# A change to a kernel

A Trainium2 kernel in raw Bass. Each change is traced through the code before it is run; then its result is given, and at the end why.

## The inputs

From the reference program:

~~~python
D_MODEL = 1024
BATCH = 1
SEQ = 512
DEPTH = 1
N_HEADS_A = 8
HEAD_DIM = 64
WIDTH_A = N_HEADS_A * HEAD_DIM
IDX_HEADS = 8
IDX_DIM = 64
TOPK_MAX = 256
N_HEADS_B = 8
WIDTH_B = N_HEADS_B * HEAD_DIM
N_BUCKETS = 32
MAX_DISTANCE = 128
PEER_HEADS = 8
N_KEYS = 128
N_EXPERTS = N_KEYS * N_KEYS
PEER_QDIM = 256
PEER_HALF = PEER_QDIM // 2
PEER_TOPK = 16
Q_BLOCK = 128
TOK_CHUNK = 128
EPS = 1e-6
IN_SPLIT_SIZES = (WIDTH_A, WIDTH_A, WIDTH_A,
                  IDX_HEADS * IDX_DIM, IDX_DIM, IDX_HEADS,
                  WIDTH_B, WIDTH_B, WIDTH_B,
                  D_MODEL, D_MODEL)
IN_WIDTH = 3 * WIDTH_A + IDX_HEADS * IDX_DIM + IDX_DIM + IDX_HEADS + 3 * WIDTH_B + 2 * D_MODEL
CHUNK = 64
N_META = 16
D_MIX = D_MODEL
D_ATTN = D_MIX // 2
N_HEADS = D_ATTN // HEAD_DIM
D_POOL = D_MIX - D_ATTN
POOL_WINDOWS = (2, 4, 8, 16)
N_POOL_GROUPS = len(POOL_WINDOWS)
POOL_GROUP_DIM = D_POOL // N_POOL_GROUPS
D_IN = 3 * D_ATTN + N_HEADS + D_POOL
def setup_inputs(seed=0):
    out = dict(first_inputs(seed))
    for name, value in second_inputs(seed + 1).items():
        if name != "x":
            out[name + "_2"] = value
    return out
def setup_inputs(seed=0):
    import zlib
    import numpy as np
    out = dict(_drawn_inputs(seed))
    spreads = {}
    factors = {'b_ada': 5.187,
     'norm1_g': 4.415,
     'norm2_g': 3.623,
     'rel_bias': 3.854,
     'q_norm_w_2': 6.209,
     'k_norm_w_2': 8.0}
    for name, (base, spread) in spreads.items():
        noise = np.random.default_rng([zlib.crc32(name.encode()), seed]).standard_normal(out[name].shape)
        drawn = base * np.exp(spread * noise) if base else spread * noise
        out[name] = __import__('jax').numpy.asarray(drawn.astype(out[name].dtype))
    for name, factor in factors.items():
        out[name] = (out[name] * factor).astype(out[name].dtype)
    return out
~~~

## The kernel

This version passes the check below. Parts that the changes do not touch are left out, as marked.

~~~python
import concourse.bass as bass
from concourse import mybir
from contextlib import ExitStack, contextmanager
P = 128
D = 1024
KT = D // P
T = 512
TT = T // P
META = 16
L2 = META + T
NH, DH = 8, 64
HP = NH // 2
TOPK = 128
BUCKETS = 32
REL = T + P - 1
PH, NK, PK = 8, 128, 16
ADA = 6 * D // P
# ... lines 18 to 21 left out
HIGHS = 2
SLOT = 8
ADA_SLOTS, ADA_FIRST = 6, 16
ADA_ORDER = [*range(8, 16), *range(8), *range(16, ADA)]
HEADS = TT * PH
FIRST, EARLY, LEAD = 1, 5, 6
PARTS, BEST_PART = 12, 7
# ... lines 29 to 35 stand in the diff
B_IN, B_V, B_POOL, B_OUT, B_UP, B_DOWN, BLOCK = 0, 12, 16, 17, 25, 69, 93
GROUPS = [(512 * g, min(512, FF * P - 512 * g)) for g in range(-(-FF * P // 512))]
UPS, DOWNS = 2 * FF, FF
LAST = FIRST_BLOCK + BLOCK + B_UP
TILES = FIRST_BLOCK + BLOCK + UPS + DOWNS
RING_TILES = LAST + UPS + DOWNS
V_QK, V_KI, V_WI, V_PROJ, V_OUT = 0, 20, 21, 22, 30
# ... lines 43 to 50 left out
LAST_ORDER = (0, 4, 12, 13, 14, 15, 1, 5, 2, 6, 3, 7, 8, 9, 10, 11, 16)
IN_ORDER = [tuple(range(12)), tuple(m for m in LAST_ORDER if m < 12)]
# ... lines 53 to 57 left out
def choose_plan():
    todo = [(c, p) for c in range(FIRST, HEADS) for p in range(PARTS)]
    at = [[] for _ in range(HEADS * PK)]
    for n in range(HEADS * PK):
        if n < PARTS // 2:
            at[n] += [todo.pop(0), todo.pop(0)]
        elif todo and (n // PK >= EARLY or n % PK < PARTS or n < PK + PARTS // 2):
            at[n].append(todo.pop(0))
    assert not todo
    return at
# ... lines 68 to 142 left out
def last_tiles():
    order = []
    for j, (_, width) in enumerate(GROUPS):
        per = D // width
        for up in range(2):
            order += [("gate up".split()[up], j, at, per) for at in range(KT // per)]
    return order + [("down", c, at, 2) for c in range(2) for at in range(FF // 2)]
LAST_TILES = last_tiles()
def last_tile(name, j, at=None):
    return max(i for i, t in enumerate(LAST_TILES) if t[0] == name and t[1] == j and at in (None, t[2]))
# ... lines 153 to 164 left out
        self.sem = sem
    def ready(self, n):
        return n + 1 + self.CREDIT
# ... lines 168 to 171 left out
        self.eng, self.sem, self.n, self.shift = eng, sem, 0, 0
# ... lines 173 to 185 left out
def program(nc, xT, metaT, cond, w_ada, small, onehot, rel_bias, w_stream, sub_keys, experts, outT, last_out):
# ... lines 187 to 191 left out
    with ctx:
        def sb(name, shape, dtype=f32):
            return ctx.enter_context(nc.sbuf_tensor(name, shape, dtype))
        place = {}
        def sb_placed(name, shape, dtype=f32):
            place[name] = -(-nc.sbuf_base // 32) * 32
            return sb(name, shape, dtype)
        def over(name, shape, other, dtype=f32r, start=0):
            return nc.alloc_sbuf_tensor_at(name, shape, dtype, offset=place[other] + 4 * start)
# ... lines 201 to 206 left out
        ring = sb_placed("ring", [P, SLOTS, D])
        ring_low = over("ring_low", [P, SLOTS, D], "ring")
        w_high = sb_placed("w_high", [P, HIGHS, D], f32r)
        vec = sb("vec", [P, SMALL])
        mod = sb("mod", [P, ADA])
# ... lines 212 to 242 left out
        def inside(a, at, *shape):
# ... lines 244 to 246 left out
            a = a[:, at:at + n]
# ... lines 248 to 252 left out
        qk = take(20, T)
        QI, KA, QA, KB, QB = 0, 4, 8, 12, 16
        ki = take(T)
# ... lines 256 to 258 left out
        gates = take(16, T)
# ... lines 260 to 262 left out
        logit = [sq[:, 0, 0:T], sq[:, 1, 0:T], take(T), take(T)]
        wi_rows = sq[0:NH, 0, 0:T]
        work = used[0]
        bias_rows = take(NH, T)
        y_low = [over("ya_low", [P, HP, T], "arena", start=work), over("yb_low", [P, HP, T], "arena", start=KB * T)]
        used[0] = work
        rel_row = take(2 * T)[0:NH, 0:REL]
        onehot_sb = take(1024)[0:BUCKETS, 0:REL]
        used[0] = 0
        y_high = [take_rounded("ya_high", HP, T), over("yb_high", [P, HP, T], "arena", start=QB * T)]
        merged_high = take_rounded("merged_high", KT, T)
        merged_low = over("merged_low", [P, KT, T], "arena", start=gates_at)
        used[0] = gates_at
        ada = take(ADA_SLOTS, D)
        v_high = take_rounded("v_high", 2, D)
        cvec = inside(arena, masks_at, D)
        used[0] = gates_at
        later = [None, inside(arena, used[0], 2, 2 * P), inside(arena, used[0] + 4 * P, 2, P)]
        relu = [take(T) for _ in range(2)]
        score = [None] + [take(P * (i + 1)) for i in range(1, TT)]
        az = [take(2, T - P * i) for i in range(TT)]
        early = {i: [None, None] for i in (3, 2)}
        for c in range(2):
            early[3][c], early[2][c] = take(2, P), take(2, 2 * P)
            assert c or used[0] <= gates_at + ADA_SLOTS * D
        late = {i: take(2, T - P * i) for i in (1, 0)}
        assert used[0] <= gates_at + 16 * T
# ... lines 290 to 294 left out
        h_tok = take(TT, D)
        rows_at = used[0]
        rows = take(SLOT, 2 * D)
        small_at = used[0]
        used[0] = h_tok_at + D
        keys = take(16, NK)
        qh = [take(T) for _ in range(2)]
        used[0] = small_at
        spare = over("spare", [P, 2 * D], "hn_high", f32)
        acc = spare[:].rearrange("p (a b) -> p a b", b=D)
# ... lines 305 to 329 left out
        tail_of_hn = nc.alloc_sbuf_tensor_at("hn_rest", [P, KT * L2 - 2 * D], f32, offset=place["hn_high"] + 8 * D)
        w_rest = nc.alloc_sbuf_tensor_at("w_rest", [P, 2 * D], f32, offset=place["w_high"])
# ... lines 332 to 335 left out
        v2_low = inside(arena, 8 * L2, 3, T)
        logs = inside(arena, 8 * L2 + 3 * T, WIDE[0])
        v2_late = inside(arena, h_tok_at, 2, T)
        square2 = inside(arena, h_tok_at + 2 * T, 3, WIDE[0])
# ... lines 340 to 353 left out
        last_high = over("last_high", [P, SLOTS, D], "arena", start=0)
# ... lines 355 to 360 left out
        assert 2 * (FF + KT) * PAIR + 1024 <= SLOT * 2 * D
        silu_rows = inside(tail_of_hn, 0, 2, 512)
        x_rows = inside(arena, h_tok_at, 2, D)
        out_rows = inside(arena, h_tok_at + 2 * D, 4, 512)
        psum = ctx.enter_context(nc.psum_tensor("psum", [P, 8 * 512], f32))
        def bank(b, width=512, start=0):
            return psum[:, b * 512 + start:b * 512 + start + width]
# ... lines 368 to 371 left out
        def wait_full(eng, g, *name):
            if g and name[0] in ("in", "v", "pool"):
                at = LAST_ORDER.index({"in": IN_ORDER[1][name[1]], "v": B_V + 3, "pool": B_POOL}[name[0]])
                eng.wait_ge(tile_done.sem, tile_done.ready(FIRST_BLOCK + BLOCK + at))
# ... lines 376 to 388 left out
        def z_both(step):
            i = TT - 1 - step % TT
            return psum[:, z_bank(step) * 512:(z_bank(step) + 2) * 512].rearrange("p (e c) -> p e c", e=2)[:, :, 0:T - P * i]
# ... lines 392 to 394 left out
        x_loaded, vec_loaded, meta_loaded, cond_loaded = (sem(n) for n in (
            "x_loaded", "vec_loaded", "meta_loaded", "cond_loaded"))
        onehot_loaded, rel_stored, bias_loaded, keys_loaded = (sem(n) for n in (
            "onehot_loaded", "rel_stored", "bias_loaded", "keys_loaded"))
        ada_ready = [sem(f"ada_ready{i}") for i in range(ADA_SLOTS)]
        rows_ready = [sem(f"rows_ready{i}") for i in range(SLOT)]
        out_stored = [sem(f"out_stored{a}") for a in range(2)]
        consts_done = sem("consts_done")
        cum_stored, cum_loaded = sem("cum_stored"), sem("cum_loaded")
        signals = {"pe": [], "act": [], "dve": [], "pool": []}
        def signal(engine, name):
            s = Signal(sem(name))
            signals[engine].append(s)
            return s
# ... lines 409 to 414 stand in the diff
        high_ready = signal("act", "high_ready")
        sq_ready = signal("act", "sq_ready")
        sq_used = signal("pe", "sq_used")
        root_ready = signal("act", "root_ready")
        hn_ready = signal("dve", "hn_ready")
        dense_dve = signal("dve", "dense_dve")
        dense_act = signal("act", "dense_act")
# ... lines 422 to 513 left out
        def _(sp_eng):
            eng = sp_eng
            def ada_load(n):
                if n >= ADA_SLOTS:
                    eng.wait_ge(ada_used.sem, ada_used.ready(n - ADA_SLOTS))
                eng.dma_start(ada[:, n % ADA_SLOTS, :], w_ada[ADA_ORDER[n]]).then_inc(ada_ready[n % ADA_SLOTS], 16)
# ... lines 520 to 530 left out
            eng.dma_start(cvec[:], cond.to_broadcast([P, D])).then_inc(cond_loaded, 16)
# ... lines 532 to 544 left out
            for n in range(ADA_FIRST, ADA_FIRST + ADA_SLOTS):
                ada_load(n)
            for m in range(FIRST_BLOCK - SLOTS - FIRST_BLOCK % SLOTS):
                refill(m + SLOTS)
                for n in range(ADA_FIRST + ADA_SLOTS + 2 * m, min(ADA_FIRST + ADA_SLOTS + 2 * m + 2, ADA)):
# ... lines 550 to 568 left out
        def _(pe):
            mm = nc.tensor.matmul
# ... lines 571 to 576 left out
            def part(a, *index):
                return tuple(half[index] for half in a)
            def product(out, a, b, start, stop):
                mm(out, a[0], b[0], start=start, stop=False)
                mm(out, a[0], b[1], start=False, stop=False)
                return mm(out, a[1], b[0], start=False, stop=stop)
            def mean_square(c, k):
                pe.wait_ge(sq_ready.sem, sq_ready.ready(SQ0[c] + k))
                mm(bank(3), mean_ones[:], sq[:, k % 2, META:], start=k == 0, stop=k == KT - 1)\
# ... lines 586 to 613 left out
            hn_parts = (hn_high, hn_low)
            pe.wait_ge(consts_done, 1)
            pe.wait_ge(onehot_loaded, 32)
            for a in range(2):
                w = min(512, REL - a * 512)
                last = mm(bank(4 + a, w)[0:NH, :], rel_sb[:], onehot_sb[:, a * 512:a * 512 + w], start=True, stop=True)
# ... lines 620 to 625 stand in the diff
                w = tile(S_QK, m)
                pe.wait_ge(dense_dve.sem, dense_dve.free(m, 2))
                dense(bank(m % 2), w, rhs).then_inc(tile_done.sem, 1)
            with pe.Fori(0, 4) as q:
                for j in range(4):
                    w = tile(S_QK + 4, j, q, 4)
# ... lines 632 to 639 left out
            def index_product(n):
# ... lines 641 to 643 left out
                mm(bank(4 + n % 2, P * (i + 1)), qk[r, QI + h // 2, i * P:(i + 1) * P],
# ... lines 645 to 661 left out
            for c in range(TT):
                last = mm(bank(6, NH, c * NH), wi_rows[:, c * P:(c + 1) * P], ident[0:NH, 0:NH], start=True, stop=True)
# ... lines 664 to 666 left out
            def z_product(out, q, e, i, start, stop):
                r = slice(64 * e, 64 * e + 64)
                return mm(out, qk[r, KB + q, i * P:(i + 1) * P], qk[r, QB + q, i * P:T], start=start, stop=stop)
            def z_pair(step):
# ... lines 671 to 673 left out
                for e in range(2):
                    z_product(bank(z_bank(step) + e, T - i * P), p, e, i, True, True).then_inc(z_done.sem, 1)
            def sums(step):
                p, i = step // TT, TT - 1 - step % TT
                pe.wait_ge(sp_gated.sem, sp_gated.ready(step))
                out = [bank(u_bank(step, e), T - i * P) for e in range(2)]
# ... lines 680 to 685 left out
                for e in range(2):
                    last = mm(out[e], neg_tri[:], sp_of(p, i)[:, e, :], start=False, stop=i == TT - 1)
                    if i < TT - 1:
                        last = mm(out[e][:, P:2 * P], neg_ones[:], sp_of(p, i + 1)[:, e, 0:P], start=False, stop=i == 2)
                    if i < 2:
                        last = mm(out[e][:, 2 * P:], neg_ones[:], later[i + 1][:, e, :], start=False, stop=True)
                    last.then_inc(u_done.sem, 1)
            def weighted(step):
# ... lines 694 to 697 left out
                for first, last in ((0, P), (P, T - i * P))[:1 + (i < TT - 1)]:
                    for e in range(2):
                        m = 2 * p + e
                        ins = mm(bank(7, last - first, i * P + first)[64 * e:64 * e + 64, :],
                                 v[:, i, (NH + m) * DH:(NH + m + 1) * DH], az[i][:, e, first:last],
                                 start=i == TT - 1, stop=i == 0 and first > 0)
                        if last == T - i * P:
# ... lines 705 to 718 left out
            def scores(s):
                q, i = s // TT, s % TT
                pe.wait_ge(s_taken.sem, s_taken.free(2 * s + 1, 2))
                for e in range(2):
                    r = slice(64 * e, 64 * e + 64)
                    mm(bank(2 + e, P * (i + 1)), qk[r, QA + q, i * P:(i + 1) * P], qk[r, KA + q, 0:P * (i + 1)],
# ... lines 725 to 740 left out
            def values(s):
# ... lines 742 to 745 left out
                for j in range(i + 1):
                    for e in range(2):
                        h = 2 * q + e
                        last = mm(bank(6 + q % 2, P, i * P)[64 * e:64 * e + 64, :], v[:, j, h * DH:(h + 1) * DH],
# ... lines 750 to 802 left out
            def key_scores(j, q=0, per=0):
                pe.wait_ge(dense_act.sem, dense_act.ready(A_WQ + q * per + j))
                pe.wait_ge(key_taken.sem, key_taken.free(q * per + j, 2))
                for i in range(TT):
                    last = mm(bank(2 + j % 2, P, i * P), qh[j % 2][:, i * P:(i + 1) * P],
                              keys[:, q * per + j, :], start=True, stop=True)
                last.then_inc(key_done.sem, 1)
            def token_rows(n):
# ... lines 811 to 814 left out
                for k in range(KT):
                    out = bank(6 if n == 0 else 2, P, k * P)
                    mm(out, hn_high[:, k, tokens], ident_r[:], start=True, stop=False)
                    last = mm(out, hn_low[:, k, tokens], ident_r[:], start=False, stop=True)
# ... lines 819 to 830 left out
            def combine(n):
# ... lines 832 to 834 left out
                for odd in range(2):
                    s = (n + odd) % SLOT
                    pe.wait_ge(diag_done.sem, diag_done.ready(n + odd))
                    for a in range(2):
                        for t in range(4):
                            k = slice(QUART * t, QUART * t + QUART)
                            b = t ^ (2 * odd + a)
                            last = mm(bank(4 + 2 * odd + a)[QUART * b:QUART * b + QUART, :], diag[k, s, :],
                                      rows[k, s, D + a * 512:D + (a + 1) * 512], start=c == 0, stop=c == P - 2)
                        if a == 1:
                            last.then_inc(rows_used.sem, 1)
            def turn(j, part_of):
# ... lines 847 to 855 left out
                for c in range(4):
                    own_k = slice((4 * part_of + c) * P, (4 * part_of + c + 1) * P)
                    mm(bank(0, P, c * P), acc[:, 0, own_k], own[0], start=True, stop=False)
                    last = mm(bank(0, P, c * P), acc[:, 1, own_k], own[1], start=False, stop=True)
                last.then_inc(f_done.sem, 1)
            def block2(g):
# ... lines 862 to 942 left out
                def in_product(r, ks):
                    w = stationary(B_IN + LAST_ORDER.index(IN_ORDER[1][r]))
                    b = taken("in", r) if 0 in ks else bank_of(g, "in", r)
                    for k in ks:
                        if r == 0:
                            pe.wait_ge(nt_ready.sem, nt_ready.ready(2 * g * KT + k))
                        last = mm(bank(b, wide), w[:, k, :], n_t[:, k, 0:wide], start=k == 0, stop=k == KT - 1)
                    if KT - 1 in ks:
                        last.then_inc(tile_done.sem, 1)
                def square_sum(r):
                    c = taken("square", r)
                    pe.wait_ge(square2_ready.sem, square2_ready.ready(g * 8 + r))
                    mm(bank(c, wide), half_ones[:], square2[:, r % 3, 0:wide], start=True, stop=True)\
                        .then_inc(bank_full[c], 1)
                def forget_gates():
                    b = taken("forget")
                    for k in range(KT):
                        last = mm(bank(b, wide)[0:NH, :], vec[:, B_FG + k * NH:B_FG + (k + 1) * NH], n_t[:, k, 0:wide],
                                  start=k == 0, stop=k == KT - 1)
                    last.then_inc(bank_full[b], 1)
                def value_rows(t, at):
                    w = weights(at).rearrange("p (k m) -> p k m", m=T)
                    for c in range(2):
                        if t == 0:
                            taken("v", c)
                        for k in range(2):
                            last = mm(bank(bank_of(g, "v", c)), n_t[:, 2 * t + k, meta + c * P:meta + (c + 1) * P],
                                      w[:, k, :], start=t + k == 0, stop=t + k == 4)
                    last.then_inc(tile_done.sem, 1)
                def pool_products():
                    w = stationary(B_POOL)
                    for c in range(4):
# ... lines 975 to 977 left out
                        last = mm(bank(b, PAIR, c % 2 * PAIR), w[:, c, :], pooled[g][:, c, :], start=True, stop=True)
                    last.then_inc(tile_done.sem, 1)
                for m in range(12 if g == 0 else 0):
# ... lines 981 to 983 left out
                    for k in range(KT):
                        if k == 4:
                            yield from ticks.until(T_IN + 2 * m + 1)
                        if k == 4 and 3 <= m < 11:
                            c = taken("square", m - 3)
                            pe.wait_ge(square2_ready.sem, square2_ready.ready(g * 8 + m - 3))
                            mm(bank(c, wide), half_ones[:], square2[:, (m - 3) % 3, 0:wide], start=True, stop=True)\
# ... lines 991 to 993 left out
                        last = mm(bank(b, wide), w[:, k, :], n_t[:, k, 0:wide], start=k == 0, stop=k == KT - 1)
# ... lines 995 to 998 left out
                for t in range(4 if g == 0 else 0):
                    for c in range(3):
                        yield from ticks.until(T_V + 3 * t + c)
                        if c == 0:
                            w = weights(B_V + t).rearrange("p (k m) -> p k m", m=T)
# ... lines 1004 to 1007 left out
                        for k in range(2):
                            last = mm(bank(b)[0:META if c == 2 else P, :], n_t[:, 2 * t + k, rows_of], w[:, k, :],
# ... lines 1010 to 1015 left out
                def scores(u):
# ... lines 1017 to 1026 left out
                    for at, upto in (((512, keys_to),) if keys_to > 512 else ()) + ((0, min(keys_to, 512)),):
                        out = bank(b, upto - at, at)
                        mm(out, q2[r, h // 2, q_tokens], k2[r, h // 2, at:upto], start=True, stop=False)
                        if g == 0:
                            mm(out, neg_pick[0:NH, h:h + 1].to_broadcast([NH, P]), cum[0:NH, at:upto],
                               start=False, stop=False)
                        from_mask = max(at, first_mask)
                        last = mm(bank(b, upto - from_mask, from_mask), ident[:],
                                  masked[g][:, from_mask - first_mask:upto - first_mask], start=False, stop=True)
                        last.then_inc(bank_full[b + (at == 512)], 1)
# ... lines 1037 to 1049 left out
                def values(u):
# ... lines 1051 to 1060 left out
                    mm(out, v_meta[0:META, own_h], prob_t[u % 2][0:META, 4, :], start=True, stop=False)
                    for j in range(i + 1):
                        last = mm(out, v2[j][:, own_h], prob_t[u % 2][:, j, :], start=False, stop=j == i)
# ... lines 1064 to 1100 left out
                for m in range(KT):
# ... lines 1102 to 1106 left out
                    for k in range(KT):
                        if k == 4:
                            yield from ticks.until(T_O + 2 * m + 1)
                        last = mm(bank(b, PAIR), w[:, k, :], mix[:, k, :], start=k == 0, stop=k == KT - 1)
# ... lines 1111 to 1121 left out
                for t in range(2 * FF):
# ... lines 1123 to 1125 left out
                    for k in range(KT):
# ... lines 1127 to 1130 left out
                        last = mm(bank(b, PAIR), w[:, k, :], n_t[:, k, 0:PAIR], start=k == 0, stop=k == KT - 1)
                    last.then_inc(tile_done.sem, 1)
                for m in range(KT):
                    b = bank_of(g, "down", m)
                    for f in range(FF):
# ... lines 1136 to 1143 left out
                        last = mm(bank(b, PAIR), w[:, f % 8, :], act_ff[f], start=f == 0, stop=f == FF - 1)
# ... lines 1145 to 1170 left out
        def _(act):
            op = nc.scalar.activation
            start(act, "act")
            steps = Steps(act, own["act"])
            def hold():
                act.sem_inc(held["act"], 1)
            act.dma_start(vec[:], small).then_inc(vec_loaded, 16)
            act.dma_start(rel_sb[:], rel_bias).then_inc(onehot_loaded, 16)
# ... lines 1179 to 1184 stand in the diff
                if same >= 0 and not S_V + 2 <= n < S_V + 4 and not S_WQ + 2 <= n < S_WQ + 4:
                    act.wait_ge(tile_done.sem, tile_done.ready(same))
                op(rounded(n), ring[:, n % SLOTS, :], ACT.Copy).then_inc(w_rounded.sem, 1)
            def high_parts(c, first, shift=None):
                for k in range(KT):
                    act.wait_ge(normed.sem, normed.ready(c * KT + k))
                    if shift is None:
# ... lines 1192 to 1213 left out
            high_parts(0, META, mod[:, 0:KT])
# ... lines 1215 to 1252 left out
            def weights(step, e):
                i = TT - 1 - step % TT
                act.wait_ge(u_masked.sem, u_masked.ready(2 * step + e))
                op(az[i][:, e, :], bank(u_bank(step, e), T - i * P), ACT.Exp).then_inc(a_done.sem, 1)
# ... lines 1257 to 1303 left out
            for m in (0, 8, 4, 12):
                op(gates[:, m:m + 4, :], gates[:, m:m + 4, :], ACT.Sigmoid).then_inc(gates_done.sem, 1)
                if m != 0:
                    high(S_PROJ + 2 + (8, 4, 12).index(m))
# ... lines 1308 to 1310 left out
            high_parts(1, META, mod[:, 24:32])
# ... lines 1312 to 1365 left out
            def sum_out(j):
                act.wait_ge(rows_used.sem, rows_used.ready(j * P + P - 1))
                act.wait_ge(f_done.sem, f_done.free(j, 1))
                op(acc[:], psum[:, 4 * 512:8 * 512].rearrange("p (a b) -> p a b", b=D), ACT.Copy)\
                    .then_inc(acc_done.sem, 1)
            def block2(g):
# ... lines 1372 to 1383 left out
                def last_rows():
# ... lines 1385 to 1387 left out
                    for i in range(len(LAST_TILES)):
# ... lines 1389 to 1392 left out
                        for j, (_, width) in enumerate(GROUPS):
                            if i == last_tile("gate", j) + 1:
                                act.wait_ge(tile_done.sem, tile_done.ready(LAST + i - 1))
                                for t in range(2):
                                    if j:
                                        act.wait_ge(act_done.sem, act_done.ready(2 * j - 2 + t))
                                    op(silu_rows[:, t, 0:width], bank(t, width), ACT.Silu).then_inc(silu_done.sem, 1)
# ... lines 1400 to 1471 left out
                def take_pool(c):
                    b = full("pool", c // 2)
                    ins = op(mix[:, 4 + c, :], bank(b, PAIR, c % 2 * PAIR), ACT.Copy, scale=vec[:, PS + c:PS + c + 1])
# ... lines 1475 to 1542 left out
                if g:
# ... lines 1544 to 1552 left out
                    for u in range(19):
# ... lines 1554 to 1558 left out
                        for r in range(3, 12):
                            if LAST_DENSE.index((r, 1)) // 2 == u:
# ... lines 1561 to 1594 left out
                for f in range(FF):
# ... lines 1596 to 1599 left out
                    steps(op(silu[:, f % 2, :], bank(b, PAIR), ACT.Silu))
# ... lines 1601 to 1632 left out
        def _(pool):
# ... lines 1634 to 1636 left out
            for a, value in ((ident, 0.0), (ones, 1.0), (neg_ones, -1.0), (neg_tri, -1.0),
                             (half_ones, 0.0), (mean_ones, 1.0 / D), (eps, EPS), (causal, 0.0), (strict, 0.0)):
# ... lines 1639 to 1660 left out
            nc.gpsimd.dma_start(bias_rows, bass.AP(tensor=rel_dram.tensor, offset=rel_dram.offset,
                                                 ap=[[1, P], [REL + 1, NH], [1, T]])).then_inc(bias_loaded, 16)
# ... lines 1663 to 1672 left out
            def gather(n):
# ... lines 1674 to 1680 left out
                nc.gpsimd.indirect_dma_start(
                    rows[:, s, :], None, experts,
                    bass.IndirectOffsetOnAxis(ap=eidx[:, n // P % 2, n % P:n % P + 1], axis=0)).then_inc(rows_ready[s], 16)
# ... lines 1684 to 1691 left out
        def _(dve):
# ... lines 1693 to 1698 left out
                steps.wait()
                hold()
            def stt(out, a, s, b, op0, op1):
                return V.scalar_tensor_tensor(out=out, in0=a, scalar=s, in1=b, op0=op0, op1=op1)
            def ttr(out, a, b, op0, op1, accum):
                return V.tensor_tensor_reduce(out=out, in0=a, in1=b, scale=1.0,
                                              scalar=0.0 if op1 == ALU.add else -TAKEN,
# ... lines 1706 to 1713 stand in the diff
                steps(V.tensor_tensor(mod[:, first:last], mod[:, first:last], vec[:, B_ADA + first:B_ADA + last], ALU.add))
            def low(n):
                dve.wait_ge(w_rounded.sem, w_rounded.ready(n))
                V.tensor_tensor(ring_low[:, n % SLOTS, :], ring[:, n % SLOTS, :], rounded(n).bitcast(f32), ALU.subtract)\
                    .then_inc(w_split.sem, 1)
            def root(c):
                dve.wait_ge(root_ready.sem, root_ready.ready(MS[c]))
            dve.wait_ge(cond_done.sem, cond_done.ready(0))
            for n in range(KT):
                ada_tile(n)
            dve.wait_ge(vec_loaded, 16)
            dve.wait_ge(ada_used.sem, ada_used.ready(KT - 1))
            steps(V.tensor_tensor(mod[:, 8:16], mod[:, 8:16], vec[:, B_ADA + 8:B_ADA + 16], ALU.add))
            ada_tile(KT)
            steps.wait()
            steps(stt(gain1[:], mod[:, 8:16], 1.0, vec[:, G1:G1 + KT], ALU.add, ALU.mult))
            def norm(c, first, gain, parts, shift=None, dst=hn):
                if c:
                    root(c)
                for k in range(KT + 2):
# ... lines 1734 to 1736 left out
                    if k >= 2:
                        c = k - 2
                        dve.wait_ge(high_ready.sem, high_ready.ready(parts * KT + c))
                        high = hn_high[:, c, first:].bitcast(f32)
                        stt(hn_low[:, c, first:], hn[:, c, first:], shift[:, c:c + 1], high,
                            ALU.add, ALU.subtract).then_inc(hn_ready.sem, 1)
            def low_part(low, raw, high):
                steps(V.tensor_copy(high, raw))
                steps.wait()
# ... lines 1746 to 1755 stand in the diff
                    low(k - 1)
                if k >= 2:
                    c = k - 2
                    dve.wait_ge(high_ready.sem, high_ready.ready(c))
                    stt(hn_low[:, c, META:], hn[:, c, META:], mod[:, c:c + 1], hn_high[:, c, META:].bitcast(f32),
                        ALU.add, ALU.subtract).then_inc(hn_ready.sem, 1)
# ... lines 1762 to 1769 left out
            for m in range(20):
# ... lines 1771 to 1776 left out
                for n in range(ADA_FIRST + 2 * m, min(ADA_FIRST + 2 * m + 2, ADA)):
                    ada_tile(n)
            ada_bias(ADA_FIRST, ADA)
# ... lines 1780 to 1786 left out
            steps(stt(gain2[:], mod[:, 32:40], 1.0, vec[:, G2:G2 + KT], ALU.add, ALU.mult))
# ... lines 1788 to 1791 left out
            def masks():
                for i in range(1, TT):
# ... lines 1794 to 1797 left out
                    steps(V.tensor_tensor(score[i][:, w - P:w], score[i][:, w - P:w], causal[:], ALU.add))
# ... lines 1799 to 1807 left out
            def add_head(n):
# ... lines 1809 to 1813 left out
                else:
                    dve.wait_ge(relu_used.sem, relu_used.ready(n - 1))
                    ins = stt(score[i], relu[n % 2][:, 0:w], wi[:, i, h:h + 1], score[i], ALU.mult, ALU.add)
# ... lines 1817 to 1833 left out
            def softplus(step):
# ... lines 1835 to 1839 left out
                stt(sp_of(p, i), z_both(step), 0.0, az[i], ALU.max, ALU.add).then_inc(sp_done.sem, 1)
# ... lines 1841 to 1848 left out
            def add_later(step):
# ... lines 1850 to 1852 left out
                if i == 2:
                    steps(V.tensor_tensor(later[2], sp_of(p, 2)[:, :, P:], sp_of(p, 3), ALU.add))
                else:
                    own_sp = sp_of(p, 1)
                    steps(V.tensor_tensor(later[1][:, :, 0:P], own_sp[:, :, P:2 * P], sp_of(p, 2)[:, :, 0:P], ALU.add))
                    steps(V.tensor_tensor(later[1][:, :, P:], own_sp[:, :, 2 * P:], later[2], ALU.add))
                tell(dve, steps, later_ready)
            def mask_out(step, e):
                dve.wait_ge(u_done.sem, u_done.ready(2 * step + e))
                u = bank(u_bank(step, e), P)
                V.tensor_tensor(u, u, strict[:], ALU.add).then_inc(u_masked.sem, 1)
# ... lines 1864 to 1879 left out
            for s in range(-1, S + 1):
# ... lines 1881 to 1884 left out
                for n in (2 * s + 2, 2 * s + 3) if s + 1 < S else ():
# ... lines 1886 to 1889 left out
                    steps(V.tensor_tensor(lg, bank(2 + n % 2, w), bias_rows[:, 2 * q + n % 2, 0:w][:, ::-1], ALU.add))
                    steps.wait()
                    V.tensor_tensor_reduce(out=lg, in0=lg, in1=mask[i], scale=1.0, scalar=-TAKEN, op0=ALU.add,
# ... lines 1893 to 1900 left out
            for q in range(2):
                for j in range(4):
# ... lines 1903 to 1909 left out
                    steps(V.tensor_tensor(gates[:, m, :], gates[:, m, :], gates[:, m + 8, :], ALU.add))
# ... lines 1911 to 1914 left out
            for m in range(KT):
                dve.wait_ge(tile_done.sem, tile_done.ready(S_OUT + m))
                stt(x[:, m, META:], bank(OUT_BANK[m % 2]), mod[:, 16 + m:17 + m], x[:, m, META:], ALU.mult, ALU.add)\
                    .then_inc(dense_dve.sem, 1)
                low(S_OUT + m + 2)
            norm(1, META, gain2, 1, mod[:, 24:32])
            def bc(a, dims, axis):
                return a.unsqueeze(axis).to_broadcast(dims)
            def choose(n):
# ... lines 1924 to 1946 left out
                steps(V.tensor_tensor(cand[:], bc(top[:, 0, :], [P, PK, PK], 2), bc(top[:, 1, :], [P, PK, PK], 1), ALU.add))
# ... lines 1948 to 1979 left out
                steps(V.tensor_reduce(epart[:], hots, AX, ALU.add))
                steps.wait()
                steps(stt(eidx[:, j % 2, h * PK:(h + 1) * PK], epart[:, 0, :], float(NK), epart[:, 1, :], ALU.mult, ALU.add))
# ... lines 1983 to 1990 left out
            def dots(n):
# ... lines 1992 to 1994 left out
                ttr(u, u, h_tok[:, n // P, :], ALU.mult, ALU.add, pre[:, s:s + 1]).then_inc(pre_done.sem, 1)
# ... lines 1996 to 2003 left out
            def block2(g):
# ... lines 2005 to 2021 left out
                def last_rows():
# ... lines 2023 to 2032 left out
                    for i in range(len(LAST_TILES) + 1):
# ... lines 2034 to 2051 left out
                        for c in range(2):
                            if i == last_tile("down", c) + 1:
# ... lines 2054 to 2056 left out
                                for t in range(2):
                                    V.tensor_tensor(out_rows[:, 2 * c + t, :], bank(6 + t if c == 0 else t),
                                                    x_rows[:, t, c * 512:(c + 1) * 512], ALU.add).then_inc(o_ready.sem, 1)
                        last_lows(i + 2)
                if g == 0:
                    steps(V.tensor_scalar(neg_pick[0:NH, :], ident[0:NH, 0:NH], -1.0, None, ALU.mult))
                    for c, scale in enumerate((0.125, -0.125)):
                        steps(V.tensor_scalar(col[:, 12 + c:13 + c], vec[:, QN:QN + 1], scale, None, ALU.mult))
# ... lines 2065 to 2075 left out
                def scale_in(r):
# ... lines 2077 to 2080 left out
                    gain = col[:, 12 + g:13 + g] if m < 4 else vec[:, QN + 1:QN + 2]
# ... lines 2082 to 2085 left out
                def forget_sums():
                    b = full("forget")
                    steps(V.tensor_scalar(forget[0:NH, 0:wide], bank(b, wide)[0:NH, :], vec[0:NH, BF:BF + 1], None, ALU.add))
# ... lines 2089 to 2091 left out
                def cumulate():
# ... lines 2093 to 2095 left out
                    steps(V.tensor_tensor_scan(cum[0:NH, cols], ones[0:NH, 0:1].to_broadcast([NH, wide]),
                                               forget[0:NH, 0:wide], 0.0, ALU.mult, ALU.add))
                    steps.wait()
                    if g:
                        steps(V.tensor_scalar(cum[0:NH, cols], cum[0:NH, cols], cum[0:NH, lo - 1:lo], None, ALU.add))
                        steps.wait()
                    dve.sem_inc(cum_ready.sem, 1)
                def trailing_means(c):
# ... lines 2104 to 2106 left out
                    src, at = u, 0
                    for a in range(c + 1):
                        yield
                        dst = sums_of[g][a % 2]
                        at += 1 << a
                        steps(V.tensor_tensor(dst[:, at:META + PAIR], src[:, at:META + PAIR],
                                              src[:, at - (1 << a):META + PAIR - (1 << a)], ALU.add))
# ... lines 2114 to 2118 left out
                def row_top(u):
# ... lines 2120 to 2123 left out
                    if g:
# ... lines 2125 to 2130 left out
                        steps(ttr(prob[u % 2][:, 0:keys_to], cum_rows[:, u // 2, 0:keys_to],
                                  psum[:, b * 512:b * 512 + keys_to], ALU.add, ALU.min, col[:, u % 2:u % 2 + 1]))
# ... lines 2133 to 2162 left out
                else:
# ... lines 2164 to 2169 left out
                    for u in range(17):
# ... lines 2171 to 2176 left out
                        for r in range(8, 12):
                            if LAST_DENSE.index((r, 1)) // 2 + 1 == u:
                                for _ in trailing_means(r - 8):
                                    pass
                for m in range(KT):
                    yield from ticks.until(T_O + 2 * m + 4)
                    b = full("out", m)
                    steps(V.tensor_tensor(x[:, m, tokens], bank(b, PAIR), x[:, m, tokens], ALU.add))
# ... lines 2185 to 2204 left out
                for m in range(KT):
# ... lines 2206 to 2210 left out
                    steps(V.tensor_tensor(outb[:, m % 2, :], bank(b, PAIR), x[:, m, tokens], ALU.add))
# ... lines 2212 to 2217 left out
            for n in range(FIRST):
                for part_of, _ in enumerate(choose(n)):
                    if part_of in (4, 9):
                        low(S_WQ + 4 + (4, 9).index(part_of))
            low(S_WQ + 6)
            low(S_WQ + 7)
            steps(V.tensor_tensor(ident_quart, ident[:, 0:QUART], ident[:, QUART:2 * QUART], ALU.add))
            for t in range(2, 4):
                steps.wait()
                steps(V.tensor_tensor(ident_quart, ident_quart, ident[:, QUART * t:QUART * (t + 1)], ALU.add))
# ... lines 2228 to 2254 left out
def tiles(w):
    k, m = w.shape
    return w.reshape(k // P, P, m // P, P).transpose(2, 1, 0, 3).reshape(m // P, P, k)
def columns(vector):
    return vector.reshape(-1, P).T
def kernel(**inputs):
    import numpy as np
    import concourse.bacc as bacc
    from concourse.bass_utils import run_bass_kernel_spmd
    a = {n: np.asarray(v) for n, v in inputs.items()}
    w_in = a["w_in"][0]
    cut = np.split(w_in, np.cumsum([512, 512, 512, 512, 64, 8, 512, 512, 512, 1024]), axis=1)
    qa, ka, va, qi, ki, wi, qb, kb, vb, ga, gb = cut
    w_in2 = a["w_in_2"][0]
    q2, k2, v2, fg, u2 = np.split(w_in2, np.cumsum([512, 512, 512, 8]), axis=1)
    pad = lambda w, m: np.concatenate([w, np.zeros((w.shape[0], m - w.shape[1]), w.dtype)], axis=1)
    both = np.concatenate([a["w_proj_a"][0], a["w_proj_b"][0]], axis=0)
    gate, up = tiles(a["w_gate_2"][0]), tiles(a["w_up_2"][0])
    down = tiles(a["w_down_2"][0])
    down = np.concatenate([down, np.zeros((KT, P, (24 - FF) * P), down.dtype)], axis=2)
    down = down.reshape(KT, P, 3, D).transpose(0, 2, 1, 3).reshape(3 * KT, P, D)
    pools = pad(a["w_pool_2"][0].transpose(1, 0, 2).reshape(P, 4 * P), D)[None]
    v_rows = v2.reshape(4, 2, P, 512).transpose(0, 2, 1, 3).reshape(4, P, D)
    wide_tiles = lambda w: w.reshape(-1, D // w.shape[1], P, w.shape[1]).transpose(0, 2, 1, 3).reshape(-1, P, D)
    last = [wide_tiles(a[n][0][:, at:at + width]) for at, width in GROUPS for n in ("w_gate_2", "w_up_2")]
    last += [wide_tiles(a["w_down_2"][0][:, c * 512:(c + 1) * 512]) for c in range(2)]
    stream = np.concatenate([
        tiles(np.concatenate([qi, ka, qa, kb, qb], axis=1)), tiles(np.concatenate([ki, ki], axis=1)),
        tiles(pad(wi, P)), tiles(np.concatenate([va, vb, ga, gb], axis=1)), tiles(both),
        tiles(a["w_out"][0]), tiles(a["peer_wq"][0]), tiles(np.concatenate([q2, k2, u2], axis=1)),
        v_rows, pools, tiles(a["w_out_2"][0]),
        np.stack([gate, up], axis=1).reshape(2 * FF, P, D), down, *last], axis=0)
    assert stream.shape[0] == TILES, stream.shape
    twice = lambda w: np.concatenate([w, w])
    small = np.concatenate([
        columns(a["b_ada"][0]), columns(a["norm1_g"][0]), columns(a["norm2_g"][0]), columns(a["final_g"]),
# ... lines 2291 to 2297 stand in the diff
    bucket = np.where(dist < BUCKETS // 2, np.maximum(dist, 0), np.minimum(far, BUCKETS - 1))
# ... lines 2299 to 2305 stand in the diff
    }
    arrays = {n: np.ascontiguousarray(v) for n, v in arrays.items()}
    nc = bacc.Bacc("TRN2", target_bir_lowering=False, num_devices=1)
    args = [nc.dram_tensor(n, v.shape, mybir.dt.from_np(v.dtype), kind="ExternalInput").ap()
            for n, v in arrays.items()]
    out = [nc.dram_tensor(n, shape, mybir.dt.float32, kind="ExternalOutput").ap()
           for n, shape in (("outT", (D, PAIR)), ("last_out", (PAIR, D)))]
    program(nc, *args, *out)
    r = run_bass_kernel_spmd(nc, [arrays], core_ids=[0])
    return np.concatenate([r.results[0]["outT"].T, r.results[0]["last_out"]])[None]
~~~

## The check

Each version is built for the chip and then run in the instruction-level simulator with its race detector on. The run must end, and the outputs must be finite and agree with the reference within bounds. A version can fail by a data race, a semaphore race, a deadlock, NaN or inf, wrong values, a read of memory that it has not written, or a refusal by the build. The simulator fills memory that was never written with NaN and refuses most reads of bytes that still belong to an earlier tile.

## Change 1, to the kernel above

~~~diff
--- before.py
+++ after.py
@@ -29,7 +29,9 @@
 IDX_SCALE = 64 ** -0.5 * 8 ** -0.5
 B_ADA, G1, G2, GF, N1, N2, QN, PS, BF = 0, 48, 56, 64, 72, 80, 88, 90, 94
 B_FG = 96
-SMALL = B_FG + KT * NH
+B_C = B_FG + KT * NH
+SMALL = B_C + KT
+ADA_PRODUCTS = (9, 11, 13)
 S_QK, S_KI, S_WI, S_V, S_GATE = 0, 20, 21, 22, 30
 S_PROJ, S_OUT, S_WQ = 46, 54, 62
 FIRST_BLOCK = 78
@@ -409,6 +411,7 @@
         tile_done = signal("pe", "tile_done")
         ada_used = signal("dve", "ada_used")
         cond_done = signal("act", "cond_done")
+        shift_done = signal("pe", "shift_done")
         w_rounded = signal("act", "w_rounded")
         w_split = signal("dve", "w_split")
         normed = signal("dve", "normed")
@@ -620,6 +623,16 @@
             last.then_inc(rel_done.sem, 1)
             for k in range(KT):
                 mean_square(0, k)
+            def shift_products(c, n):
+                j = n % ADA_SLOTS
+                pe.wait_ge(ada_ready[j], 16 * (n // ADA_SLOTS + 1))
+                for k in range(KT):
+                    last = mm(bank(6, 1, c), ada[:, j, k * P:(k + 1) * P], vec[:, B_C + k:B_C + k + 1],
+                              start=k == 0, stop=k == KT - 1)
+                last.then_inc(shift_done.sem, 1)
+            pe.wait_ge(cond_done.sem, cond_done.ready(1))
+            for c, n in enumerate(ADA_PRODUCTS):
+                shift_products(c, n)
             rhs = part(hn_parts, ALL, ALL, slice(META, L2))
             first_two(S_QK, 0)
             for m in range(2, 4):
@@ -1179,6 +1192,8 @@
             act.dma_start(onehot_sb, onehot).then_inc(onehot_loaded, 16)
             act.wait_ge(cond_loaded, 16)
             op(cvec[:], cvec[:], ACT.Silu).then_inc(cond_done.sem, 1)
+            act.wait_ge(vec_loaded, 16)
+            op(vec[:, B_C:B_C + KT], vec[:, B_C:B_C + KT], ACT.Silu).then_inc(cond_done.sem, 1)
             def high(n):
                 act.wait_ge(ring_ready[n % SLOTS], 16 * (n // SLOTS + 1))
                 same = n - (4 if S_V + 4 <= n < S_GATE + 2 or S_WQ + 4 <= n < S_WQ + 6 else 2)
@@ -1706,8 +1721,14 @@
                                               op0=op0, op1=op1, accum_out=accum)
             def ada_tile(n):
                 j = n % ADA_SLOTS
+                at = ADA_ORDER[n]
+                if n in ADA_PRODUCTS:
+                    c = ADA_PRODUCTS.index(n)
+                    dve.wait_ge(shift_done.sem, shift_done.ready(c))
+                    V.tensor_tensor(mod[:, at:at + 1], bank(6, 1, c), vec[:, B_ADA + at:B_ADA + at + 1], ALU.add)\
+                        .then_inc(ada_used.sem, 1)
+                    return
                 dve.wait_ge(ada_ready[j], 16 * (n // ADA_SLOTS + 1))
-                at = ADA_ORDER[n]
                 ttr(ada[:, j, :], ada[:, j, :], cvec[:], ALU.mult, ALU.add, mod[:, at:at + 1]).then_inc(ada_used.sem, 1)
             def ada_bias(first, last):
                 dve.wait_ge(ada_used.sem, ada_used.ready(last - 1))
@@ -1746,10 +1767,13 @@
                 steps(V.tensor_tensor(low, raw, high.bitcast(f32), ALU.subtract))
             for k in range(KT + 2):
                 if k < KT:
-                    if k + 1 < KT:
+                    if KT + k in ADA_PRODUCTS:
+                        ada_tile(KT + k)
+                    if k + 1 < KT and KT + k + 1 not in ADA_PRODUCTS:
                         ada_tile(KT + k + 1)
                     dve.wait_ge(ada_used.sem, ada_used.ready(KT + k))
-                    steps(V.tensor_tensor(mod[:, k:k + 1], mod[:, k:k + 1], vec[:, B_ADA + k:B_ADA + k + 1], ALU.add))
+                    if KT + k not in ADA_PRODUCTS:
+                        steps(V.tensor_tensor(mod[:, k:k + 1], mod[:, k:k + 1], vec[:, B_ADA + k:B_ADA + k + 1], ALU.add))
                     if k == 0:
                         root(0)
                 if k in (1, 2):
@@ -2291,7 +2315,12 @@
         columns(a["norm1_w_2"][0]), columns(a["norm2_w_2"][0]), columns(twice(a["q_norm_w_2"][0])),
         columns(twice(a["k_norm_w_2"][0])), columns(a["pool_scale_2"][0]),
         np.concatenate([a["b_fgate_2"][0], np.zeros(P - NH, w_in.dtype)])[:, None],
-        np.zeros((P, 1), w_in.dtype), fg.reshape(KT, P, NH).transpose(1, 0, 2).reshape(P, KT * NH)], axis=1)
+        np.zeros((P, 1), w_in.dtype), fg.reshape(KT, P, NH).transpose(1, 0, 2).reshape(P, KT * NH),
+        columns(a["c"].reshape(D))], axis=1)
+    ada = a["w_ada"][0].T.reshape(ADA, P, D).copy()
+    for n in ADA_PRODUCTS:
+        at = ADA_ORDER[n]
+        ada[at] = tiles(a["w_ada"][0][:, at * P:(at + 1) * P])[0]
     dist = np.arange(REL) - (P - 1)
     far = BUCKETS // 2 + (np.log(np.maximum(dist, 1).astype(np.float32) / (BUCKETS // 2))
                           / np.float32(np.log(128 / (BUCKETS // 2))) * (BUCKETS // 2)).astype(np.int32)
@@ -2299,7 +2328,7 @@
     onehot = (np.arange(BUCKETS)[:, None] == bucket[None]).astype(np.float32)
     arrays = {
         "xT": a["x"][0].T, "metaT": a["meta_tokens_2"].T, "cond": a["c"],
-        "w_ada": a["w_ada"][0].T.reshape(ADA, P, D), "small": small, "onehot": onehot,
+        "w_ada": ada, "small": small, "onehot": onehot,
         "rel_bias": a["rel_bias"], "w_stream": stream,
         "sub_keys": a["peer_sub_keys"][0].reshape(2 * PH, NK, P).transpose(2, 0, 1),
         "experts": np.concatenate([a["peer_u"][0], a["peer_v"][0]], axis=1),
~~~

### Trace

1. The diff, hunk by hunk.
 - Constants: `B_C = 160`, `SMALL = 168`, `ADA_PRODUCTS = (9, 11, 13)`. `vec` grows by 8 columns, 32 bytes a partition.
 - Signals: `shift_done`, owned by PE.
 - PE: `shift_products` waits on `ada_ready[j]`, reads an `ada` slot and `vec[:, B_C..]`, writes `bank(6, 1, c)` and increments `shift_done`. It is preceded by a wait on `cond_done.ready(1)`.
 - ACT: waits for `vec_loaded`, applies Silu to `vec[:, 160:168]` and increments `cond_done` a second time.
 - DVE `ada_tile`: for the three products it adds bank 6 to the bias, writes `mod` and increments `ada_used`.
 - DVE loop: the place of the product tiles and the bias add change.
 - Host: `small` gains the columns of `c`, three tiles of `w_ada` get another layout, and `"w_ada": ada` is passed.

2. Host values. `ADA_ORDER[9], [11], [13]` are 1, 3, 5. `tiles` of a [1024, 128] slice gives `[p, k*128+m] = w[k*128+p, m]`. `columns(c)` gives `vec[p, B_C+k] = c[k*128+p]`. The matmul with `ada[:, j, k*P:(k+1)*P]` stationary contracts over p and, through `start=k == 0, stop=k == KT - 1`, over k. The output partition is m, which matches the per-partition layout of `mod[:, at]`. The appended block starts at 96 + 64 = 160 and is 8 wide, so `SMALL` agrees with the concatenation.

3. Does PE read `vec` before it is loaded and activated? ACT waits `vec_loaded` 16, then runs the second Silu. PE waits `cond_done.ready(1)`, which needs both ACT increments. DVE keeps waiting for `ready(0)`, the `cvec` Silu. Other readers of `vec` use columns below 160. This is ordered.

4. DVE loop by hand. Before it, tiles 0 to 8 are issued.
 - k=0: 8 is not a product; 9 is one, so it is skipped; the wait is for `ready(8)`, and column 0 gets its bias.
 - k=1: `ada_tile(9)`, then `ada_tile(10)`, wait `ready(9)`, no second bias.
 - k=2: 11 is skipped, wait `ready(10)`, bias for column 2.
 - k=3: 11 and 12. k=5: 13 and 14. k=6: 15. k=7: none.
 The order of `ada_used` stays 9, 10, ..., 15, each once. Column 1 is complete when `ada_used.ready(9)` passes, before any later DVE work of that trip. Its bias is included once. `ada_bias(ADA_FIRST, ADA)` starts at 16, so it does not touch these columns.

5. Slot reuse. n=9 uses slot 3 and waits 32; n=11 uses slot 5 and waits 32; n=13 uses slot 1 and waits 48. Can SP overwrite slot 3 under PE? Load 15 waits `ada_used.ready(9)`. That increment is on the DVE op that waited `shift_done.ready(0)`, which sits on PE's last matmul of the product. The overwrite follows PE's read.

6. Can the engines wait in a circle? PE's last product needs load 13, which needs `ada_used.ready(7)`, issued by DVE before its root wait. The mean-square products precede the shift products on PE, so `root(0)` does not wait for them. DVE at k=1 waits for product 0, whose slot load needs only `ready(3)`. Load 15 now depends indirectly on the mean squares, while load 16 already did, since tile 10 used to be issued after `root(0)`. The exact placement of the x loads on SP is left out. No printed cycle appears.

7. Operand rules. The stationary operand and the moving [128, 1] column are fp32 in SBUF, and the output is one fp32 column in PSUM. The DVE add has one PSUM tensor and one SBUF tensor, which satisfies the limit of one PSUM tensor input. `mod` and `vec` are SBUF. The space total cannot be formed from what is printed, and the growth is 32 bytes.

8. Accumulation bits. Product 1's `start=True` clears the bits of all of bank 6 and leaves column 0's data intact. Product 0 is already finished, so nothing accumulates there afterwards. The values remain right.

9. Bank 6 between engines. PE writes columns 0, 1, 2 of one bank on all four quadrants. DVE reads column 0 after `dve.wait_ge(shift_done.sem, shift_done.ready(c))` with c=0, so only product 0 has to be finished. PE goes straight on to column 1, and its only wait is `pe.wait_ge(ada_ready[j], ...)`. Does that wait order it against the read? Load 11 needs `ada_used.ready(5)` and load 13 needs `ready(7)`. Both increments come before `ada_tile(9)`; neither says that DVE has read column 0 or has not started. So matmuls of n=11 or n=13 may write bank 6 while DVE reads column 0, and n=13 may overlap the read of column 1.
 The Trainium skill's PSUM page states that a TensorE write and a VectorE read in one bank and quadrant collide even at disjoint columns, so the guard must be by bank. Here there is none.

10. Does timing hide it? Before k=1 DVE must finish tile 8 and `root(0)`, which waits on ACT after the same mean squares that PE has just finished. PE may well be through product 1 by then. Product 13 also depends on a DMA released by tile 7. That is a matter of speed; no semaphore establishes it.

11. Contrast with neighbouring printed code. `key_scores` writes four column blocks of a bank and increments once after all, and `pool_products` signals after its last product. `scores` in `block2` puts its early part (`at == 512`) in another bank. The new per-column signal inside one bank departs from this pattern.

12. Later writes of bank 6, such as the `wi_rows` products, come after dense work gated by `dense_dve`, which DVE produces after these reads. That reuse is ordered.

13. Weighing. Values, slots and counters trace cleanly, and no cycle is visible. The one fault is the unordered access of bank 6 between PE's products for n=11 and n=13 and DVE's reads of earlier columns. The bytes are disjoint, so detection depends on bank granularity and possibly on overlap. The forecast is a PSUM bank conflict reported as a data race, with considerable room for a pass if only bytes or actual overlap are compared.

Verdict before the run: it fails with a data race (chance of passing: 44 in 100).

### Result

The version failed with a data race.

~~~text
PsumBankConflict: PSUM bank conflict (core 0): PE WRITE(psum) and the earlier DVE READ(psum) both use PSUM bank 6, partitions 0-31, and nothing orders them: the earlier instruction is DVE instruction #23 and engine PE is only synchronized with DVE instructions through #12.
Prior Instruction I-18010 : DVE TensorTensor wait:S[shift_done]>=5 out=[dt.float32@mod_set+1:[[48, 128], [1, 1]]] in=[dt.float32@psum_set+3072:[[4096, 128], [1, 1]], dt.float32@vec_set+1:[[168, 128], [1, 1]]] op=AluOpType.add  update:S[ada_used]++1
Current Instruction I-762 :  PE Matmult wait:S[ada_ready5]>=32 out=[dt.float32@psum_set+3073:[[4096, 128], [1, 1]]] in=[dt.float32@vec_set+160:[[168, 128], [1, 1]], dt.float32@arena_set+20000:[[31010, 128], [1, 128]]] start_tensor_calc=True stop_tensor_calc=False tile_size=(128, 128) tile_position=(0, 0) 
~~~

## Trying a fix

Step 9 found it: DVE #23 reads bank 6 column 0 (offset 3072) for tile 9, while PE's product 11 writes column 1 (3073) after only `ada_ready5` >= 32, synchronized through DVE #12. PE must wait for each preceding product's `ada_used` increment before writing again.

~~~diff
--- before.py
+++ after.py
@@ -625,4 +625,6 @@
                 mean_square(0, k)
             def shift_products(c, n):
+                if c:
+                    pe.wait_ge(ada_used.sem, ada_used.ready(ADA_PRODUCTS[c - 1]))
                 j = n % ADA_SLOTS
                 pe.wait_ge(ada_ready[j], 16 * (n // ADA_SLOTS + 1))
~~~

Product 11 now follows DVE's tile 9, and product 13 follows tile 11, so both conflicts close. No counter or space total changes. DVE's tiles 9 and 11 need only earlier products, mean squares finished before them, and ACT's normalized parts, so no circle appears. Dense work already needs all of `hn`. The remaining risk is a left-out bank 6 use or SP order, or a fault hidden behind this one. Chance of passing: 85 in 100.

The patched version passed the check.

The pass confirms that the two added waits satisfy the by-bank check and build no deadlock; the patched version was not run on a chip. It cures the fault. PE can no longer begin the next product during DVE's add. "PE must wait" is too strong: a bank for each product would also serve, as `scores` separates its early part. The forecast's "Dense work already needs all of `hn`" rests on the left-out `first_two`. Its "need only" leaves out the `ada` loads and ACT's rounding: before tile 11 DVE also runs `low(0)` and `low(1)`, which wait for `w_rounded`. In `high`, tiles 0 and 1 wait for no `tile_done`, since `same` is negative, so the printed lines show no circle there either.

## Why change 1 failed

Different engines must be ordered per PSUM bank and 32-partition quadrant, even for disjoint columns; the rule is in the PSUM page of the Trainium skill. Before the change `ada_tile` formed these products on DVE from SBUF, so no PE write met a DVE read here.

A chip could be harmed too (not run): a TensorE write overlapping a VectorE read raises `PSUM_COLLISION` and can give the reader wrong data. It needs overlap in time, which nothing in the failing version prevents.

The trace in hindsight. The forecast was right, and step 9 decided it. Steps 2 and 5 hold on recount: slots 3, 5 and 1, waits 32, 32 and 48, and `SMALL` 168. The result settles the doubt in step 13: the check works by bank and asks for ordering, disjoint bytes notwithstanding. Step 10's timing remarks could not have closed the hazard. Step 12 leans on left-out lines (`first_two`, the `wi_rows` waits), and step 6 on the left-out SP loads; the patched version shows neither as a fault in the simulator. The n=13 writes lacked the same ordering against DVE's reads of columns 0 and 1, though no message reported them.

To carry over. When a change gives several TensorE products their own columns of one PSUM bank in the same quadrants and signals each separately to VectorE or ScalarE, check that each later product is ordered after the earlier column's read, or that the read is ordered after that product. One signal after the last product, as in `key_scores`, or separate banks, also meets the rule. A wait on an input load covers that read only if the load was itself released after it.
